# A change to a kernel

A Trainium2 kernel in Tile. Each change is traced through the code before it is run; then its result is given, and at the end why.

## The inputs

From the reference program:

~~~python
D_MODEL = 1024
BATCH = 1
SEQ = 128
DEPTH = 1
DEC_BATCH = 1
DEC_SEQ = 1024
PAST_LEN = 128
GRID_W = 64
POS_THETA = 10000.0
EPS = 1e-6
N_MOD = 6
A_GROUPS = 4
A_GROUP_DIM = 128
A_WIDTH = A_GROUPS * A_GROUP_DIM
CHUNK_MLP = 128
H_B = 4
DK = 128
DV = 128
QK_WIDTH = H_B * DK
V_WIDTH = H_B * DV
CHUNK_REC = 32
IN_SPLITS = (A_WIDTH, A_WIDTH, QK_WIDTH, QK_WIDTH, QK_WIDTH, V_WIDTH, V_WIDTH, D_MODEL, D_MODEL)
IN_WIDTH = A_WIDTH * 2 + QK_WIDTH * 3 + V_WIDTH * 2 + D_MODEL * 2
PEER_HEADS = 8
N_KEYS = 128
N_EXPERTS = N_KEYS * N_KEYS
PEER_TOPK = 16
PEER_QHALF = 128
PEER_QDIM = 2 * PEER_QHALF
PEER_BLOCK = 128
kernel_name = "hybrid_gmlp_hgrn2_peer_diffusion_step"
_first_inputs = setup_inputs
_narrow_inputs = setup_inputs
~~~

The reference program's inputs, by name, type and shape:

~~~text
x_prompt: float32 [1, 128, 1024]
x_sample: float32 [1, 1024, 1024]
state_hgrn: float32 [1, 1, 2, 4, 128, 128]
c: float32 [1, 1024]
c_ctx: float32 [1024]
w_ada: float32 [1, 1024, 6144]
b_ada: float32 [1, 6144]
norm1_g: float32 [1, 1024]
w_in: float32 [1, 1024, 5632]
sgu_norm_g: float32 [1, 512]
w_spatial: float32 [1, 4, 128, 128]
b_spatial: float32 [1, 4, 128]
hgrn_lb: float32 [2, 2, 512]
hgrn_norm_g: float32 [1, 4, 128]
w_proj_a: float32 [1, 512, 1024]
w_proj_b: float32 [1, 512, 1024]
w_out: float32 [1, 1024, 1024]
norm2_g: float32 [1, 1024]
peer_w_q: float32 [1, 1024, 2048]
peer_sub_keys: float32 [1, 8, 2, 128, 128]
peer_u: float32 [1, 16384, 1024]
peer_v: float32 [1, 16384, 1024]
final_norm_g: float32 [1024]
~~~

## The kernel

This version passes the check below. Parts that the changes do not touch are left out, as marked.

~~~python
from collections import deque
from contextlib import ExitStack
import numpy as np
import concourse.bass as bass
import concourse.tile as tile
from concourse import mybir
from concourse._compat import with_exitstack
F32 = mybir.dt.float32
F32R = mybir.dt.float32r
F16 = mybir.dt.float16
U8 = mybir.dt.uint8
U32 = mybir.dt.uint32
I32 = mybir.dt.int32
AF = mybir.ActivationFunctionType
OP = mybir.AluOpType
AX = mybir.AxisListType
D = 1024
NT = 9
NS = 8
EPS = 1e-6
CF = {}
NGR = 4
RATE = (2, 2, 1, 3, 7)
OFFS = [0, 16, 24, 29, 33, 36, 38, 40] + list(range(42, 50))
LENS = [16, 8, 5, 4, 3, 2, 2, 2] + [1] * 8
NC_ = 50
TB = 32
OT = 8
GI = 4
U_ZI, U_HG, U_GR = 0, 4, 16
GATHER = [0, 1, 2, 3]
DENSE = [5, 6, 7, 8, 4]
ND = len(DENSE)
TD = 128 * ND
RES = 3
ROT = ND - RES
@with_exitstack
def hybrid_kernel(ctx, tc, x_all, pos, c2t, w_ada, b_ada, wst, wspt, bsp, lbraw, vecs, fng, skt, state,
                  ut, urow, vrow, masks, ident_d, small, y_p, y_s, ns):
    nc = tc.nc
    V, A, P, G = nc.vector, nc.scalar, nc.tensor, nc.gpsimd
    consts = ctx.enter_context(tc.tile_pool(name="consts", bufs=1, side="left"))
    dram = ctx.enter_context(tc.tile_pool(name="dram", bufs=1, space=bass.MemoryType.DRAM))
    psum = ctx.enter_context(tc.tile_pool(name="psum", bufs=1, space=bass.MemoryType.PSUM))
    def pmm(name="pmm"):
        return psum.tile([128, 512], F32, name=name, tag="mm", bufs=6)
    def ptp(name="ptp"):
        return psum.tile([128, 512], F32, name=name, tag="tp", bufs=2)
    xs_d = dram.tile([NT, 128, D], F32, name="xs_d")
    x1_d = dram.tile([NT, 128, D], F32, name="x1_d")
    gate_d = dram.tile([4, D], F32, name="gate_d")
    G_d = dram.tile([TD // TB, 128, 128, TB], F32, name="G_d")
    hT_d = dram.tile([2, 128, 8, 512], F32, name="hT_d")
    h2T_d = dram.tile([2, 128, 8, TD], F32, name="h2T_d")
    mg_d = [dram.tile([2, 128, 8, 512], F32, name=f"mg_d{g}") for g in range(2)]
    o_d = dram.tile([NT, 128, 512], F32, name="o_d")
    h2r_d = dram.tile([NT, 128, D], F32, name="h2r_d")
    ident = consts.tile([128, 128], F32, name="ident")
    nc.sync.dma_start(ident, ident_d)
    nhalf = consts.tile([128, 16], F32, name="nhalf")
    V.memset(nhalf, -0.5)
    vec = consts.tile([128, 24], F32, name="vec")
    nc.sync.dma_start(vec, vecs)
    modT = consts.tile([128, 4, 8, 2], F32, name="modT")
    aT = consts.tile([128, 2, 8, 2], F32, name="aT")
    oss = consts.tile([128, NT, 4], F32, name="oss")
    hgh = consts.tile([128, 4], F32, name="hgh")
    V.tensor_scalar(hgh, vec[:, 20:24], 0.5, None, op0=OP.mult)
    lb = consts.tile([128, 3, 8], F32, name="lb")
    def rstd_of(pool, ss, n, k=1):
        r = pool.tile([128, k], F32, name="rstd", tag=f"rstd{k}", bufs=4)
        G.tensor_scalar(r, ss, 1.0 / n, EPS, op0=OP.mult, op1=OP.add)
        G.tensor_tensor(r, r, nhalf[:, 0:k], op=OP.pow)
        return r
    def split(src, H, L):
        A.activation(H, src, AF.Copy)
        V.tensor_tensor(out=L, in0=src, in1=H.bitcast(F32), op=OP.subtract)
    def mmx(ps, a, b, first, last):
        if len(a) == 1:
            P.matmul(ps, a[0], b[0], start=first, stop=last)
        else:
            P.matmul(ps, a[0], b[0], start=first, stop=False)
            P.matmul(ps, a[0], b[1], start=False, stop=False)
            P.matmul(ps, a[1], b[0], start=False, stop=last)
    def cut(parts, *ix):
        return [p[ix] for p in parts]
    def rap(t, off, dims):
        a = t[:]
        return bass.AP(tensor=a.tensor, offset=a.offset + off, ap=[list(a.ap[0])] + dims)
    ph1 = ExitStack()
    wp = ph1.enter_context(tc.tile_pool(name="wp", bufs=2, side="right"))
    def load_unit(src):
        raw = wp.tile([128, 1024], F32, name="wraw", bufs=3)
        nc.sync.dma_start(raw, src)
        return raw
    choose_q, gather_q = deque(), deque()
    def advance(q, n):
        while q and n > 0:
            try:
                next(q[0])
                n -= 1
            except StopIteration:
                q.popleft()
    rate = {"choose": 0, "gather": 0}
    def unit(u, native=False):
        advance(choose_q, rate["choose"])
        advance(gather_q, rate["gather"])
        raw = load_unit(wst[u])
        if native:
            return [raw]
        H = wp.tile([128, 1024], F32R, name="wH", bufs=2)
        L = wp.tile([128, 1024], F32R, name="wL", bufs=2)
        split(raw, H, L)
        return [H, L]
    p0 = ph1.enter_context(tc.tile_pool(name="p0", bufs=1, side="right"))
    c2 = p0.tile([128, 8, 2], F32, name="c2")
    nc.sync.dma_start(c2, c2t)
    cth = p0.tile([128, 8, 2], F32, name="cth")
    A.activation(cth, c2, AF.Tanh, scale=0.5)
    sc2 = p0.tile([128, 8, 2], F32, name="sc2")
    V.scalar_tensor_tensor(sc2, cth, 1.0, c2, op0=OP.add, op1=OP.mult)
    V.tensor_scalar(sc2, sc2, 0.5, None, op0=OP.mult)
    kinds = {0: ("T", 0), 1: ("T", 1), 2: ("G", 0), 3: ("T", 2), 4: ("T", 3), 5: ("G", 1)}
    def ada(m):
        for half in range(2):
# ... lines 126 to 133 left out
            bt = p0.tile([2, 512], F32, name="bt", bufs=1)
# ... lines 135 to 150 left out
    def norm_T(pool, xn, which, cnd, parts, back=None, to_dram=None):
        n = len(xn)
        T = n * 128
        for k in range(8):
# ... lines 155 to 159 left out
            else:
                full = pool.tile([128, 512], F32, name="full", tag="h512", bufs=CF['h512'])
            A.activation(full[:, 0:T], pt[:, 0:T], AF.Identity, scale=aT[:, which, k, cnd:cnd + 1],
                         bias=modT[:, 2 * which, k, cnd:cnd + 1])
            if to_dram is not None:
                z2 = [pool.tile([128, 512], F32R, name="z" + z, bufs=2) for z in "HL"]
# ... lines 166 to 172 left out
    def norm_rows(pool, x):
        ss = pool.tile([128, 1], F32, name="ss", bufs=4)
        sqj = pool.tile([128, D], F16, name="sqj", tag="sqj", bufs=1)
        A.activation(sqj, x, AF.Square, accum_out=ss)
        r = rstd_of(pool, ss, D)
        A.activation(x, x, AF.Copy, scale=r)
        return x
    def norm1(pool, tiles, parts, to_dram=None):
        xn = []
        for t in tiles:
            x = pool.tile([128, D], F32, name="x", tag="row4", bufs=CF['row4'])
            nc.sync.dma_start(x, x_all[t])
            if t > 0:
                pe = pool.tile([128, D], F32, name="pe", bufs=2)
                nc.sync.dma_start(pe, pos[t - 1])
                V.tensor_tensor(out=x, in0=x, in1=pe, op=OP.add)
                nc.sync.dma_start(xs_d[t], x)
            xn.append(norm_rows(pool, x))
        norm_T(pool, xn, 0, 0 if tiles[0] == 0 else 1, parts, to_dram=to_dram)
    def proj_rows(u0, opd, n, evac, native, half=None):
        ps = [pmm("prow") for _ in range(n)]
        for u in range(4):
            w = unit(u0 + u, native)
            o = [opd(2 * u), opd(2 * u + 1)]
            for i in range(n):
                for kk in range(2):
                    k = 2 * u + kk
                    mmx(ps[i], cut(o[kk], slice(None), slice(i * 128, (i + 1) * 128)),
                        cut(w, slice(None), slice(kk * 512, (kk + 1) * 512)), k == 0, k == 7)
        for i in range(n):
            evac(i, ps[i])
    def projT(ps, w, opd, nk=8, w0=0):
        for k in range(nk):
            mmx(ps, cut(w, slice(None), slice((w0 + k) * 128, (w0 + k + 1) * 128)), opd(k), k == 0, k == nk - 1)
    def hgrn(pool, blocks, proj, vsrc, states):
        NB = len(blocks)
        NTOK = NB * 128
        K2 = pool.tile([128, 2, NTOK], F32, name="K2")
        Q2 = pool.tile([128, 2, NTOK], F32, name="Q2")
        F2 = pool.tile([128, 2, NTOK], F32, name="F2")
        q = pool.tile([128, NTOK], F32, name="q")
        T2 = pool.tile([128, 2, NTOK // 2], F32, name="T2")
        for j in range(3):
            def ev(ps, s, h, j=j):
                if j == 0:
                    A.activation(q[:, s], ps, AF.Copy)
                else:
                    d = j - 1
                    ix = d * 4 + h
                    A.activation(F2[:, d, s], ps, AF.Tanh, scale=0.5)
                    V.tensor_scalar(F2[:, d, s], F2[:, d, s], lb[:, 1, ix:ix + 1], lb[:, 2, ix:ix + 1],
                                    op0=OP.mult, op1=OP.add)
                    V.tensor_scalar(K2[:, d, s], F2[:, d, s], -1.0, 1.0, op0=OP.mult, op1=OP.add)
                    V.tensor_tensor(out=Q2[:, 1 - d, s], in0=q[:, s], in1=F2[:, d, s], op=OP.mult)
            proj(j, ev)
        sets = [(b, min(4, NB - b)) for b in range(0, NB, 4)]
        ST = pool.tile([128, NB, 128], F32, name="ST", bufs=1)
# ... lines 230 to 239 left out
        for lev in range(7):
            w = 1 << lev
            Kc = pool.tile([128, NTOK], F32, name="Kc", bufs=1)
# ... lines 243 to 269 left out
        S = None
        if states is not None:
            h = blocks[0][1]
            S = [pool.tile([128, NB, 128], F32, name=f"S{d}") for d in range(2)]
            nc.sync.dma_start(S[0][:, 0, :], state[0, h])
            nc.sync.dma_start(S[1][:, NB - 1, :], state[1, h])
        for d in range(2):
# ... lines 277 to 280 left out
            for b0 in range(0, len(order), 4):
# ... lines 282 to 286 left out
                kn = pool.tile([128, 512], F32, name="kn", tag="kn", bufs=2)
# ... lines 288 to 292 left out
                if S is None:
                    sn = pool.tile([128, 512], F32, name="kn", tag="kn", bufs=2)
                    A.activation(sn[:, :n * 128], pu[:, :n * 128], AF.Copy)
                    for i, b in enumerate(ts4):
                        nc.sync.dma_start(ns[d, blocks[b][1]], sn[:, i * 128:(i + 1) * 128])
                else:
                    for i, b in enumerate(ts4):
                        V.scalar_tensor_tensor(S[d][:, b + 1 - 2 * d, :], S[d][:, b, :],
                                               F2[:, d, T128 + b:T128 + b + 1], pu[:, i * 128:(i + 1) * 128],
                                               op0=OP.mult, op1=OP.add)
        for b0, n in sets:
            po = ptp("po")
            for i in range(n):
                b = b0 + i
                o = po[:, i * 128:(i + 1) * 128]
                ts = slice(b * 128, (b + 1) * 128)
                P.matmul(o, ST[:, b, :], vsrc(*blocks[b]), start=True, stop=(S is None))
                if S is not None:
                    P.matmul(o, Q2[:, 1, ts], S[0][:, b, :], start=False, stop=False)
                    P.matmul(o, Q2[:, 0, ts], S[1][:, b, :], start=False, stop=True)
            osb = pool.tile([128, 512], F32, name="kn", tag="kn", bufs=2)
            A.activation(osb[:, :n * 128], po[:, :n * 128], AF.Copy)
            for i in range(n):
                t, h = blocks[b0 + i]
                sqj = pool.tile([128, 128], F16, name="osq", bufs=1)
                A.activation(sqj, osb[:, i * 128:(i + 1) * 128], AF.Square, accum_out=oss[:, t, h:h + 1])
                nc.sync.dma_start(o_d[t][:, h * 128:(h + 1) * 128], osb[:, i * 128:(i + 1) * 128])
    C = {}
    def top16(gp, s, v_, i_, n):
        V.max(v_[:, 0:8], s)
        V.max_index(i_[:, 0:8], v_[:, 0:8], s)
        m = gp.tile([128, 128], F32, name="mrep", bufs=2)
        V.match_replace(m[:, :n], v_[:, 0:8], s, -3.0e38)
        V.max(v_[:, 8:16], m[:, :n])
        V.max_index(i_[:, 8:16], v_[:, 8:16], m[:, :n])
    def combine(gp, t, tv, ti):
        cand = gp.tile([128, 8, NC_], F32, name="cand", bufs=1)
# ... lines 330 to 333 left out
        V.tensor_tensor(out=cand[:, :, 42:50], in0=tv[:, :, 0, 8:16],
                        in1=tv[:, :, 1, 0:1].to_broadcast([128, 8, 8]), op=OP.add)
        cv = gp.tile([128, 8, 16], F32, name="cv", bufs=1)
        cp = gp.tile([128, 8, 16], U32, name="cp", bufs=1)
        for h in range(8):
            if h % 2 == 0:
                yield
            top16(gp, cand[:, h, :], cv[:, h, :], cp[:, h, :], NC_)
        yield
        itf = gp.tile([128, 8, 2, 16], F16, name="itf", bufs=1)
        V.tensor_copy(itf, ti)
        pf = gp.tile([128, 8, 16], F16, name="pf", bufs=1)
        V.tensor_copy(pf, cp)
        res = gp.tile([128, 3, 128], F32, name="res", bufs=1)
        r3 = lambda x: x.rearrange("p (a b) -> p a b", a=8)
        cp8 = gp.tile([128, 2, 8, 16, 16], F16, name="cp8", tag="c8", bufs=1)
        cmp_, prod = cp8[:, 0], cp8[:, 1]
        SH = [128, 8, 16, 16]
        hk = lambda x: x[:, :, None, :].to_broadcast(SH)
        lp = lambda x: x[:, :, :, None].to_broadcast(SH)
        cst = lambda x: x[:, None].to_broadcast(SH)
        def tree(dst):
            for n in (8, 4, 2):
                V.tensor_tensor(out=prod[:, :, 0:n, :], in0=prod[:, :, 0:n, :], in1=prod[:, :, n:2 * n, :],
                                op=OP.add)
            V.tensor_tensor(out=dst, in0=prod[:, :, 0, :], in1=prod[:, :, 1, :], op=OP.add)
        V.tensor_tensor(out=cmp_, in0=hk(pf), in1=cst(C["coff"]), op=OP.is_ge)
        di = gp.tile([128, 8, 16], F16, name="di", bufs=1)
        V.tensor_tensor(out=di[:, :, 0:15], in0=itf[:, :, 0, 1:16], in1=itf[:, :, 0, 0:15], op=OP.subtract)
        V.memset(di[:, :, 15:16], 0.0)
        V.tensor_tensor(out=prod, in0=cmp_, in1=lp(di), op=OP.mult)
        yield
        tree(r3(res[:, 0]))
        V.tensor_tensor(out=r3(res[:, 0]), in0=r3(res[:, 0]),
                        in1=itf[:, :, 0, 0:1].to_broadcast([128, 8, 16]), op=OP.add)
        yield
        V.tensor_tensor(out=prod, in0=cmp_, in1=cst(C["clen"]), op=OP.mult)
        ro = gp.tile([128, 8, 16], F16, name="ro", bufs=1)
        tree(ro)
        V.tensor_tensor(out=pf, in0=pf, in1=ro, op=OP.subtract)
        yield
        V.tensor_tensor(out=cmp_, in0=hk(pf), in1=cst(C["cj"]), op=OP.is_equal)
        V.tensor_tensor(out=prod, in0=cmp_, in1=lp(itf[:, :, 1, :]), op=OP.mult)
        yield
        tree(r3(res[:, 1]))
        ex = gp.tile([128, 8, 16], F32, name="ex", bufs=1)
        V.tensor_tensor(out=ex, in0=cv, in1=cv[:, :, 0:1].to_broadcast([128, 8, 16]), op=OP.subtract)
        A.activation(ex, ex, AF.Exp)
        sm = gp.tile([128, 8], F32, name="sm", bufs=1)
        V.tensor_reduce(out=sm, in_=ex, axis=AX.X, op=OP.add)
        V.reciprocal(sm, sm)
        V.tensor_tensor(out=r3(res[:, 2]), in0=ex, in1=sm[:, :, None].to_broadcast([128, 8, 16]), op=OP.mult)
        yield
        if t in GATHER:
            ga = gat.tile([128, 128], F32, name=f"ga{t}")
            V.tensor_copy(ga, res[:, 2])
            ix = gat.tile([128, 128], I32, name=f"ix{t}")
            V.scalar_tensor_tensor(ix, res[:, 0], 128.0, res[:, 1], op0=OP.mult, op1=OP.add)
            gather_q.append(gather(t, ga, ix))
        else:
            pt = ptp("pidx")
            for a in range(3):
                P.transpose(pt[:, a * 128:(a + 1) * 128], res[:, a, :], ident)
            rt = gp.tile([128, 4, 128], F16, name="rt", bufs=4)
            V.tensor_copy(rt[:, 0:2].rearrange("p a b -> p (a b)"), pt[:, 0:256])
            gs = gp.tile([128, 128], F32, name="gs", bufs=1)
            V.tensor_scalar(gs, pt[:, 256:384], 16384.0, None, op0=OP.mult)
            V.tensor_copy(rt[:, 2], gs)
            V.tensor_tensor(out=rt[:, 3], in0=gs, in1=rt[:, 2], op=OP.subtract)
            choose_q.append(build_G(gp, DENSE.index(t), rt))
    def build_G(gp, i, rt):
        SH = [128, 128, OT]
        tk = lambda x: x[:, None, :].to_broadcast(SH)
        for b in range(128 // TB):
            Gs = [gp.tile([128, 64, TB], F32, name="Gs", tag="b8", bufs=4) for _ in range(2)]
            for q8 in range(TB // OT):
                oh = gp.tile([128, 4, 128, OT], F16, name="oh", tag="c8", bufs=1)
                t8 = slice(b * TB + q8 * OT, b * TB + (q8 + 1) * OT)
                yield
                V.tensor_tensor(out=oh[:, 0], in0=C["iota8"], in1=tk(rt[:, 1, t8]), op=OP.is_equal)
                V.tensor_tensor(out=oh[:, 1], in0=C["iota8"], in1=tk(rt[:, 0, t8]), op=OP.is_equal)
                V.tensor_tensor(out=oh[:, 2], in0=oh[:, 1], in1=tk(rt[:, 2, t8]), op=OP.mult)
                V.tensor_tensor(out=oh[:, 3], in0=oh[:, 1], in1=tk(rt[:, 3, t8]), op=OP.mult)
                for q4 in range(OT // 4):
                    pg = ptp("pG")
                    for tt in range(4):
                        for a in range(2):
                            P.matmul(pg[:, tt * 128:(tt + 1) * 128], oh[:, 0, :, q4 * 4 + tt],
                                     oh[:, 2 + a, :, q4 * 4 + tt], start=(a == 0), stop=(a == 1))
                    c = q8 * OT + q4 * 4
                    for z in range(2):
                        A.activation(Gs[z][:, :, c:c + 4].rearrange("p i t -> p t i"),
                                     pg.rearrange("p (t i) -> p t i", t=4)[:, :, z * 64:(z + 1) * 64],
                                     AF.Copy, scale=1.0 / 16384)
            for z in range(2):
                nc.sync.dma_start(G_d[i * (128 // TB) + b][:, z * 64:(z + 1) * 64, :], Gs[z])
    def group(gp, tiles, hpar, mgd, native):
        n = len(tiles)
        T = n * 128
        cnd = 0 if tiles[0] == 0 else 1
        opd_h = lambda k: cut(hpar, slice(None), k, slice(0, T))
        def h512(name):
            return gp.tile([128, 512], F32, name=name, tag="h512", bufs=CF['h512'])
        def newy(name):
            if native:
                return [gp.tile([128, 4, 128], F32, name=name, tag="y4", bufs=2)]
            return [gp.tile([128, 4, 512], F32R, name=name + z, tag="b8", bufs=4) for z in "HL"]
        def dest(parts, c):
            return parts[0][:, c, :] if native else h512("full")[:, 0:T]
        def finish(full, parts, c):
            if not native:
                split(full, parts[0][:, c, :], parts[1][:, c, :])
        orst = rstd_of(gp, oss[:, tiles[0]:tiles[0] + n].rearrange("p a b -> p (a b)"), 128, n * 4)
        yb = newy("yb")
        ybr = []
        def ev_zg(i, ps):
            t = tiles[i]
            th = h512("th")
            A.activation(th, ps, AF.Tanh, scale=0.5)
            V.scalar_tensor_tensor(th, th, 1.0, ps, op0=OP.add, op1=OP.mult)
            onf = gp.tile([128, 512], F32, name="on", bufs=2)
            nc.sync.dma_start(onf, o_d[t])
            on = onf.rearrange("p (a b) -> p a b", a=4)
            for c in range(4):
                V.scalar_tensor_tensor(th[:, c * 128:(c + 1) * 128], on[:, c], orst[:, i * 4 + c:i * 4 + c + 1],
                                       th[:, c * 128:(c + 1) * 128], op0=OP.mult, op1=OP.mult)
            ybr.append(th.rearrange("p (a b) -> p a b", a=4))
        u = U_GR
        proj_rows(u, opd_h, n, ev_zg, native)
        for c in range(4):
            pt = ptp("pyb")
            for i in range(n):
                P.transpose(pt[:, i * 128:(i + 1) * 128], ybr[i][:, c, :], ident)
            full = dest(yb, c)
            A.activation(full, pt[:, :T], AF.Copy, scale=hgh[:, c:c + 1])
            finish(full, yb, c)
        vr = []
        def ev_zv(i, ps):
            gv = h512("gv")
            A.activation(gv, ps, AF.Gelu_apprx_tanh)
            ss = gp.tile([128, 1], F32, name="ss", bufs=4)
            sqj = gp.tile([128, D], F16, name="sqj", tag="sqj", bufs=1)
            A.activation(sqj[:, 0:512], gv, AF.Square, accum_out=ss)
            r = rstd_of(gp, ss, 512)
            A.activation(gv, gv, AF.Copy, scale=r)
            vr.append(gv)
        proj_rows(u + 4, opd_h, n, ev_zv, native)
        ya = newy("ya")
# ... lines 482 to 498 left out
        if native:
            mg = [gp.tile([128, 8, 128], F32, name="mgp")]
        for j in range(8):
# ... lines 502 to 510 left out
            for b, y in enumerate((ya, yb)):
                ps = pmm("ppab")
                projT(ps[:, :T], w, lambda k: cut(y, slice(None), k, slice(0, T)), nk=4, w0=4 * b)
                V.scalar_tensor_tensor(gs[b][:, :T], gs[b][:, :T], 1.0, ps[:, :T], op0=OP.add, op1=OP.mult)
            if native:
                V.tensor_tensor(out=mg[0][:, j, :], in0=gs[0][:, :T], in1=gs[1][:, :T], op=OP.add)
            else:
                V.tensor_tensor(out=gs[0], in0=gs[0], in1=gs[1], op=OP.add)
                for z in range(2):
                    mz = gp.tile([128, 512], F32R, name="mz", tag="h512", bufs=CF['h512'])
                    if z == 0:
                        mH = mz
                        A.activation(mz, gs[0], AF.Copy)
                    else:
                        V.tensor_tensor(out=mz, in0=gs[0], in1=mH.bitcast(F32), op=OP.subtract)
                    nc.sync.dma_start(mgd[z][:, j, :], mz.bitcast(F32))
        xr = []
        for i in range(n):
            x = gp.tile([128, D], F32, name="xr", tag="row4", bufs=CF['row4'])
            nc.sync.dma_start(x, (x_all if tiles[i] == 0 else xs_d)[tiles[i]])
            xr.append(x)
        for half in range(2):
            s = slice(half * 512, half * 512 + 512)
            gt1 = gp.tile([128, 512], F32, name="gate1", bufs=1)
            nc.sync.dma_start(gt1, gate_d[cnd:cnd + 1, s].to_broadcast([128, 512]))
            V.tensor_scalar(gt1, gt1, 0.5, None, op0=OP.mult)
            cur = {}
            def opd_m(k):
                if native:
                    return [mg[0][:, k, :]]
                if k % 2 == 0:
                    mt = gp.tile([128, 2, 2, 512], F32R, name="mt", tag="b8", bufs=4)
                    G.dma_start(mt, mgd[:, :, k:k + 2, :].rearrange("z p k t -> p z k t"))
                    cur["m"] = mt
                return [cur["m"][:, 0, k % 2, :], cur["m"][:, 1, k % 2, :]]
            def ev_o(i, ps, s=s, gt1=gt1):
                tmp = h512("otmp")
                V.tensor_tensor(out=tmp, in0=ps, in1=gt1, op=OP.mult)
                V.tensor_tensor(out=xr[i][:, s], in0=xr[i][:, s], in1=tmp, op=OP.add)
            proj_rows(u + 36 + 4 * half, opd_m, n, ev_o, native)
        xn = []
        for i in range(n):
            nc.sync.dma_start(x1_d[tiles[i]], xr[i])
            xn.append(norm_rows(gp, xr[i]))
        if native:
            h2 = [gp.tile([128, 8, 128], F32, name="h2p")]
        else:
            h2 = [[gp.tile([128, 4, 512], F32R, name="h2" + z, tag="b8", bufs=4) for _ in range(2)] for z in "HL"]
            class Two:
                def __init__(self, a):
                    self.a = a
                def __getitem__(self, ix):
                    p, k, t = ix
                    return self.a[k // 4][p, k % 4, t]
            h2 = [Two(a) for a in h2]
        gl = [i for i in range(n) if tiles[i] in GATHER]
        def back(k, full):
            m = len(gl)
            pb = ptp("pback")
            for a, i in enumerate(gl):
                P.transpose(pb[:, a * 128:(a + 1) * 128], full[:, i * 128:(i + 1) * 128], ident)
            hb = h512("hb")
            A.activation(hb[:, :m * 128], pb[:, :m * 128], AF.Copy)
            for a, i in enumerate(gl):
                nc.sync.dma_start(h2r_d[tiles[i]][:, k * 128:(k + 1) * 128], hb[:, a * 128:(a + 1) * 128])
        norm_T(gp, xn, 1, cnd, h2, back if gl else None)
        for i in range(n):
            if tiles[i] in DENSE:
                c0 = DENSE.index(tiles[i]) * 128
                for z in range(2):
                    for kh in range(2):
                        nc.sync.dma_start(h2T_d[z][:, kh * 4:kh * 4 + 4, c0:c0 + 128],
                                          h2[z].a[kh][:, :, i * 128:(i + 1) * 128].bitcast(F32))
        tv = [gp.tile([128, 8, 2, 16], F32, name="tv", bufs=n) for _ in range(n)]
        ti = [gp.tile([128, 8, 2, 16], U32, name="ti", bufs=n) for _ in range(n)]
        opd_q = lambda k: cut(h2, slice(None), k, slice(0, T))
        for b in range(16):
            w = unit(u + 44 + b, native)
            skb = gp.tile([128, 128], F32, name="skb", bufs=2)
# ... lines 590 to 592 left out
            qs = h512("qs")
            A.activation(qs[:, :T], ps[:, :T], AF.Copy)
            pss = ptp("psc")
            for i in range(n):
                P.matmul(pss[:, i * 128:(i + 1) * 128], qs[:, i * 128:(i + 1) * 128], skb, start=True, stop=True)
            for i in range(n):
                top16(gp, pss[:, i * 128:(i + 1) * 128], tv[i][:, b // 2, b % 2, :], ti[i][:, b // 2, b % 2, :], 128)
        for i in sorted(range(n), key=lambda i: tiles[i] in GATHER):
            choose_q.append(combine(gp, tiles[i], tv[i], ti[i]))
    def gather(t, ga, ix):
        cnd = 0 if t == 0 else 1
        row = lambda name: gat.tile([128, D], F32, name=name, tag="grow", bufs=NGR)
        h2r = gat.tile([128, D], F32, name="h2r", bufs=1)
        nc.sync.dma_start(h2r, h2r_d[t])
        acc = gat.tile([128, D], F32, name="acc", bufs=1)
        for h in range(8):
            dots = gat.tile([128, 16], F32, name="dots", bufs=2)
            for k in range(16):
                ur = row("gu")
                c = h * 16 + k
                G.indirect_dma_start(out=ur, out_offset=None, in_=urow,
                                     in_offset=bass.IndirectOffsetOnAxis(ap=ix[:, c:c + 1], axis=0))
                jk = gat.tile([128, D], F16, name="jk", bufs=1)
                V.scalar_tensor_tensor(jk, ur, 1.0, h2r, op0=OP.mult, op1=OP.mult, accum_out=dots[:, k:k + 1])
                yield
            act = gat.tile([128, 16], F32, name="act", bufs=2)
            A.activation(act, dots, AF.Gelu_apprx_tanh)
            V.tensor_tensor(out=act, in0=act, in1=ga[:, h * 16:(h + 1) * 16], op=OP.mult)
            for k in range(16):
                vr = row("gv")
                c = h * 16 + k
                G.indirect_dma_start(out=vr, out_offset=None, in_=vrow,
                                     in_offset=bass.IndirectOffsetOnAxis(ap=ix[:, c:c + 1], axis=0))
                if c == 0:
                    V.tensor_scalar(acc, vr, act[:, 0:1], None, op0=OP.mult)
                else:
                    V.scalar_tensor_tensor(acc, vr, act[:, k:k + 1], acc, op0=OP.mult, op1=OP.add)
                yield
        gt2 = row("gt2")
        nc.sync.dma_start(gt2, gate_d[2 + cnd:3 + cnd, :].to_broadcast([128, D]))
        fg = row("fg")
        nc.sync.dma_start(fg, fng[None].to_broadcast([128, D]))
        final(gat, t, acc, [acc], row("x1"), gt2, fg)
    def final(pool, t, dst, src, x1, gt2, fg):
# ... lines 637 to 641 left out
        V.tensor_tensor(out=dst, in0=dst, in1=x1, op=OP.add)
        ss = pool.tile([128, 1], F32, name="ss", bufs=2)
        jk = pool.tile([128, D], F16, name="jk", bufs=1)
        A.activation(jk, dst, AF.Square, accum_out=ss)
        r = rstd_of(pool, ss, D)
        V.scalar_tensor_tensor(dst, dst, r, fg, op0=OP.mult, op1=OP.mult)
# ... lines 648 to 651 left out
    bigl = ctx.enter_context(tc.tile_pool(name="bigl", bufs=1, side="left"))
    def bigpair(name, T):
        r = [bigl.tile([128, 8, TD], F32R, name=name + z, tag="big" + z, bufs=1) for z in "HL"]
        return [x[:, :, 0:T] for x in r]
    lbr = p0.tile([128, 2, 8], F32, name="lbr")
    nc.sync.dma_start(lbr, lbraw)
    lbm = p0.tile([128, 8], F32, name="lbm")
    V.tensor_tensor(out=lbm, in0=lbr[:, 0], in1=lbr[:, 1], op=OP.max)
    lbe = p0.tile([128, 2, 8], F32, name="lbe")
    V.tensor_tensor(out=lbe, in0=lbr, in1=lbm[:, None, :].to_broadcast([128, 2, 8]), op=OP.subtract)
    A.activation(lbe, lbe, AF.Exp)
    V.tensor_tensor(out=lbm, in0=lbe[:, 0], in1=lbe[:, 1], op=OP.add)
    V.reciprocal(lbm, lbm)
    V.tensor_tensor(out=lb[:, 0], in0=lbe[:, 0], in1=lbm, op=OP.mult)
    V.tensor_scalar(lb[:, 1], lb[:, 0], -0.5, 0.5, op0=OP.mult, op1=OP.add)
    V.tensor_scalar(lb[:, 2], lb[:, 0], 0.5, 0.5, op0=OP.mult, op1=OP.add)
    def consts_of(gp, masks_too, iota):
        r = {}
        if masks_too:
            r["mk"] = gp.tile([128, 8, 128], U8, name="mk")
            for z in range(2):
                mk32 = gp.tile([128, 4, 128], I32, name="mk32", tag="kn", bufs=2)
                nc.sync.dma_start(mk32, masks[:, 4 * z:4 * z + 4, :])
                V.tensor_copy(r["mk"][:, 4 * z:4 * z + 4, :], mk32)
        if iota is not None:
            r["wsp"] = gp.tile([128, 4, 128], F32, name="wsp")
            nc.sync.dma_start(r["wsp"], wspt)
            r["bsb"] = gp.tile([128, 4, 128], F32, name="bsb")
            nc.sync.dma_start(r["bsb"], bsp[None].to_broadcast([128, 4, 128]))
            cs3 = gp.tile([128, 3, 16, 16], F16, name="cs3")
            sm33 = gp.tile([128, 1024], F32, name="sm33", tag="row4", bufs=CF['row4'])
            nc.sync.dma_start(sm33[:, 0:768], small[:, 1024:1792])
            V.tensor_copy(cs3.rearrange("p a b c -> p (a b c)"), sm33[:, 0:768])
            r["coff"], r["clen"], r["cj"] = cs3[:, 0], cs3[:, 1], cs3[:, 2]
        if iota:
            r["iota8"] = gp.tile([128, 128, OT], F16, name="iota8")
            sm32 = gp.tile([128, 1024], F32, name="sm32", tag="row4", bufs=CF['row4'])
            nc.sync.dma_start(sm32, small[:, 0:1024])
            V.tensor_copy(r["iota8"].rearrange("p a b -> p (a b)"), sm32)
        return r
    GA, GB = [5, 6, 7, 8], [1, 2, 3, 4]
    phh = ExitStack()
    h2p = phh.enter_context(tc.tile_pool(name="hTB", bufs=1, side="right"))
    pc = ExitStack()
    pcp = pc.enter_context(tc.tile_pool(name="pcp", bufs=1, side="right"))
    hTp = [pcp.tile([128, 8, 128], F32, name="hTp")]
    hTA = bigpair("hTA", 512)
    CF.update(h512=2, row4=5)
    with tc.tile_pool(name="p1", bufs=1, side="left") as p1:
        norm1(p1, [0], hTp)
        norm1(p1, GA, hTA)
        norm1(p1, GB, None, hT_d)
    gat = ctx.enter_context(tc.tile_pool(name="gat", bufs=1, side="left"))
    hTB = [h2p.tile([128, 8, 512], F32R, name="hTB" + z) for z in "HL"]
    for z in range(2):
        G.dma_start(hTB[z], hT_d[z])
    vp = pcp.tile([128, 512], F32, name="vp")
    with tc.tile_pool(name="php", bufs=1, side="right") as hp:
        C.update(consts_of(hp, True, None))
        def ev_vp(i, ps):
            A.activation(vp, ps, AF.Copy)
        proj_rows(U_ZI, lambda k: [hTp[0][:, k, :]], 1, ev_vp, True)
        def proj_p(j, ev):
            for h in range(4):
                w = unit(U_HG + h * 3 + j, True)
                ps = pmm("php")
                projT(ps[:, 0:128], w, lambda k: [hTp[0][:, k, :]])
                ev(ps[:, 0:128], slice(h * 128, (h + 1) * 128), h)
        hgrn(hp, [(0, h) for h in range(4)], proj_p, lambda t, h: vp[:, h * 128:(h + 1) * 128], None)
    CF.update(h512=5, row4=2)
    with tc.tile_pool(name="pgp", bufs=1, side="right") as hp:
# ... lines 723 to 729 left out
    rate.update(gather=RATE[0])
    hp = phh.enter_context(tc.tile_pool(name="hp", bufs=1, side="right"))
    C.update(consts_of(hp, True, None))
    vall = hp.tile([128, NS, 512], F32, name="vall")
    for g in range(2):
        def ev_v(i, ps, g=g):
            A.activation(vall[:, (1 - g) * 4 + i, :], ps, AF.Copy)
        proj_rows(U_ZI, lambda k, g=g: cut(hTs[g], slice(None), k), 4, ev_v, False)
    for h in range(4):
        def proj_s(j, ev, h=h):
            w = unit(U_HG + h * 3 + j)
            for g in range(2):
                ps = pmm("ph")
                projT(ps, w, lambda k, g=g: cut(hTs[g], slice(None), k))
                ev(ps, slice((1 - g) * 512, (2 - g) * 512), h)
        hgrn(hp, [(t, h) for t in range(1, 9)], proj_s, lambda t, h: vall[:, t - 1, h * 128:(h + 1) * 128], True)
    phh.close()
    CF.update(h512=6, row4=4)
    gp = phg.enter_context(tc.tile_pool(name="gp", bufs=1, side="right"))
    C.update(consts_of(gp, False, True))
    rate.update(gather=RATE[1])
    group(gp, GA, hTA, mg_d[0], False)
    hTBr = bigpair("hTBr", 512)
    for z in range(2):
        G.dma_start(hTBr[z], hT_d[z])
    rate.update(gather=RATE[2], choose=RATE[3])
    group(gp, GB, hTBr, mg_d[1], False)
    rate.update(choose=0, gather=0)
    h2D = bigpair("h2D", TD)
    for z in range(2):
        G.dma_start(h2D[z], h2T_d[z])
    advance(choose_q, 1000)
    phg.close()
    ph1.close()
    dp = ctx.enter_context(tc.tile_pool(name="dp", bufs=1, side="right"))
    HS = TD // 2
    po = [[pmm("pout") for _ in range(2)] for _ in range(RES)]
    accd = [dp.tile([128, D], F32, name=f"accd{i}") for i in range(ROT)]
    vt = vrow.rearrange("(e p) d -> e p d", p=128)
    def out_res(e, aH, aL, vH, vL):
        for i in range(RES):
            t = slice(i * 128, (i + 1) * 128)
            for n in range(2):
                s = slice(n * 512, n * 512 + 512)
                mmx(po[i][n], [aH[:, t], aL[:, t]], [vH[:, s], vL[:, s]], e == 0, e == 127)
    def out_rot(e, grp):
        for i in range(ROT):
            t = slice((RES + i) * 128, (RES + i + 1) * 128)
            for n in range(2):
                s = slice(n * 512, n * 512 + 512)
                pr = ptp("prot")
                for m, (aH, aL, vH, vL) in enumerate(grp):
                    mmx(pr, [aH[:, t], aL[:, t]], [vH[:, s], vL[:, s]], m == 0, m == len(grp) - 1)
                if e < GI:
                    V.tensor_copy(accd[i][:, s], pr)
                else:
                    V.tensor_tensor(out=accd[i][:, s], in0=accd[i][:, s], in1=pr, op=OP.add)
    pend = None
    grp = []
    for e in range(128):
        advance(gather_q, RATE[4])
        if e % GI == 0:
            Gt = dp.tile([128, TD // TB, GI, TB], F32, name="Gt", bufs=2)
            nc.sync.dma_start(Gt.rearrange("p b i t -> p b (i t)"),
                              G_d.rearrange("b p i t -> p b (i t)")[:, :, e * TB:(e + GI) * TB])
        ur = dp.tile([128, 1024], F32, name="ur", tag="raw", bufs=3)
        nc.sync.dma_start(ur, ut[e])
        vr = dp.tile([128, 1024], F32, name="vr", tag="raw", bufs=3)
        nc.sync.dma_start(vr, vt[e])
        uH = dp.tile([128, 1024], F32R, name="uH", bufs=2)
        uL = dp.tile([128, 1024], F32R, name="uL", bufs=2)
        split(ur, uH, uL)
        vH = dp.tile([128, 1024], F32R, name="vH", bufs=GI)
        vL = dp.tile([128, 1024], F32R, name="vL", bufs=GI)
        split(vr, vH, vL)
        a = dp.tile([128, TD], F32, name="a", bufs=2)
        for hs in range(2):
            ph = ptp("pH")
            projT(ph[:, :HS], [uH, uL], lambda k: cut(h2D, slice(None), k, slice(hs * HS, (hs + 1) * HS)))
            A.activation(a[:, hs * HS:(hs + 1) * HS], ph[:, :HS], AF.Gelu_apprx_tanh)
        a3 = a.rearrange("p (b t) -> p b t", t=TB)
        V.tensor_tensor(out=a3, in0=a3, in1=Gt[:, :, e % GI, :], op=OP.mult)
        aH = dp.tile([128, TD], F32R, name="aH", bufs=GI + 1)
        aL = dp.tile([128, TD], F32R, name="aL", bufs=GI + 1)
        split(a, aH, aL)
        if pend is not None:
            out_res(*pend)
        pend = (e, aH, aL, vH, vL)
        grp.append((aH, aL, vH, vL))
        if len(grp) == GI:
            out_res(*pend)
            pend = None
            out_rot(e, grp)
            grp = []
    gt2 = dp.tile([128, D], F32, name="gt2d")
    nc.sync.dma_start(gt2, gate_d[3:4, :].to_broadcast([128, D]))
    fgd = dp.tile([128, D], F32, name="fgd")
    nc.sync.dma_start(fgd, fng[None].to_broadcast([128, D]))
    for i in range(ND):
        dst = accd[i - RES] if i >= RES else dp.tile([128, D], F32, name="ftmp", bufs=1)
        x1 = dp.tile([128, D], F32, name="x1", tag="raw", bufs=3)
        final(dp, DENSE[i], dst, po[i] if i < RES else [dst], x1, gt2, fgd)
    advance(gather_q, 10000)
def _pos_table(n):
    r = np.repeat(np.arange(n // 64, dtype=np.float32), 64)
    col = np.tile(np.arange(64, dtype=np.float32), n // 64)
    omega = (1.0 / (10000.0 ** (np.arange(256, dtype=np.float64) / 256))).astype(np.float32)
    ar, ac = r[:, None] * omega, col[:, None] * omega
    return np.concatenate([np.sin(ar), np.cos(ar), np.sin(ac), np.cos(ac)], axis=-1).astype(np.float32)
def _masks():
    s = np.arange(128)[:, None]
    t = np.arange(128)[None, :]
    m = np.zeros((128, 8, 128), np.int32)
    for lev in range(7):
        w = 1 << lev
        m[:, lev] = (s // (2 * w) == t // (2 * w)) & (s // w != t // w)
    return m
def _layout(ins):
    f = lambda n: np.ascontiguousarray(np.asarray(ins[n], dtype=np.float32))
    def tu(w, c0):
        k = w.shape[0] // 128
        return w[:, c0:c0 + 128].reshape(k, 128, 128).transpose(1, 0, 2)
    def nu(w, c0):
        b = w[:, c0:c0 + 512].reshape(-1, 2, 128, 512).transpose(0, 2, 1, 3)
        return [x for x in b]
# ... lines 855 to 870 left out
    for b in range(16):
        units.append(tu(wq, b * 128))
    a = {}
    a["x_all"] = np.concatenate([f("x_prompt")[0], f("x_sample")[0]], axis=0).reshape(NT, 128, D)
    a["pos"] = _pos_table(1024).reshape(8, 128, D)
    a["c2t"] = np.stack([f("c_ctx"), f("c")[0]]).reshape(2, 8, 128).transpose(2, 1, 0)
    wa = f("w_ada")[0]
    a["w_ada"] = np.stack([x.reshape(128, 1024) for nb in range(12) for x in nu(wa, nb * 512)])
    a["b_ada"] = f("b_ada")[0]
    a["wst"] = np.stack([x.reshape(128, 1024) for x in units])
    a["wspt"] = f("w_spatial")[0].transpose(2, 0, 1)
    a["bsp"] = f("b_spatial")[0]
    a["lbraw"] = f("hgrn_lb").reshape(2, 8, 128).transpose(2, 0, 1)
    a["vecs"] = np.concatenate([f("norm1_g")[0].reshape(8, 128), f("norm2_g")[0].reshape(8, 128),
                                f("sgu_norm_g")[0].reshape(4, 128), f("hgrn_norm_g")[0].reshape(4, 128)]).T
    a["fng"] = f("final_norm_g")
# ... lines 887 to 891 left out
    a["masks"] = _masks()
    a["ident_d"] = np.eye(128, dtype=np.float32)
    sm = np.zeros((128, 1792), np.float32)
    sm[:, 0:1024] = np.repeat(np.arange(128), OT)
    sm[:, 1024:1280] = np.repeat(OFFS[1:] + [1000], 16)
    sm[:, 1280:1536] = np.repeat(LENS[:15] + [0], 16)
    sm[:, 1536:1792] = np.repeat(np.arange(16), 16)
    a["small"] = sm
    return {k: np.ascontiguousarray(v) for k, v in a.items()}
_OUTS = [((128, D), "float32"), ((8, 128, D), "float32"), ((2, 4, 128, 128), "float32")]
def kernel(**inputs):
# ... lines 903 to 907 left out
    for name, a in _layout(inputs).items():
        arrays[f"in_{name}_dram"] = a
        args.append(nc.dram_tensor(f"in_{name}_dram", a.shape, mybir.dt.from_np(a.dtype),
                                   kind="ExternalInput").ap())
    for i, (shape, dtype) in enumerate(_OUTS):
        dt = mybir.dt.from_np(np.dtype(dtype))
        args.append(nc.dram_tensor(f"out_{i}_dram", shape, dt, kind="ExternalOutput").ap())
    with _tile.TileContext(nc) as tc:
# ... lines 916 to 920 left out
~~~

## The check

Each version is built for the chip and then run in the instruction-level simulator with its race detector on. The run must end, and the outputs must be finite and agree with the reference within bounds. A version can fail by a data race, a semaphore race, a deadlock, NaN or inf, wrong values, a read of memory that it has not written, or a refusal by the build. The simulator fills memory that was never written with NaN and refuses most reads of bytes that still belong to an earlier tile. Tile gives a tile its slot at its first write; tiles of one tag take their slots in the order in which the code first writes them, while other ready work may be reordered; a deadlock over slots is found when the kernel is built. The race detector takes semaphore waits and drains, with what follows from them, as order. Queue order serves between TensorE's matmuls and transposes, except in the row-tile case below; on another engine it does not order a compute instruction's write after an earlier compute instruction's read, whatever the distance. It also counts as data races, when nothing orders them, two engines on one PSUM bank and 32-partition quadrant, reads included; two matmuls from different row tiles of one tiling mode into one bank and quadrant; and two Pool instructions in which different Q7 cores both read or both write the same 16 partitions, the cores being counted from each operand's start partition. A wait on an engine's compute instruction covers its earlier compute instructions. Most reads of SBUF or PSUM bytes last written under another tensor's name are refused, padding included.

## Change 1, to the kernel above

~~~diff
--- before.py
+++ after.py
@@ -20,16 +20,16 @@
 EPS = 1e-6
 CF = {}
 NGR = 4
-RATE = (2, 2, 1, 3, 7)
+RATE = (2, 2, 2, 2, 6, 3)
 OFFS = [0, 16, 24, 29, 33, 36, 38, 40] + list(range(42, 50))
 LENS = [16, 8, 5, 4, 3, 2, 2, 2] + [1] * 8
 NC_ = 50
 TB = 32
-OT = 8
+OT = 4
 GI = 4
 U_ZI, U_HG, U_GR = 0, 4, 16
-GATHER = [0, 1, 2, 3]
-DENSE = [5, 6, 7, 8, 4]
+GATHER = [0, 5, 1, 2]
+DENSE = [6, 7, 8, 3, 4]
 ND = len(DENSE)
 TD = 128 * ND
 RES = 3
@@ -93,7 +93,7 @@
         raw = wp.tile([128, 1024], F32, name="wraw", bufs=3)
         nc.sync.dma_start(raw, src)
         return raw
-    choose_q, gather_q = deque(), deque()
+    choose_q, build_q, gather_q = deque(), deque(), deque()
     def advance(q, n):
         while q and n > 0:
             try:
@@ -101,10 +101,12 @@
                 n -= 1
             except StopIteration:
                 q.popleft()
-    rate = {"choose": 0, "gather": 0}
+    rate = {"choose": 0, "build": 0, "gather": 0}
+    def tick():
+        advance(choose_q if choose_q else build_q, rate["choose" if choose_q else "build"])
+        advance(gather_q, rate["gather"])
     def unit(u, native=False):
-        advance(choose_q, rate["choose"])
-        advance(gather_q, rate["gather"])
+        tick()
         raw = load_unit(wst[u])
         if native:
             return [raw]
@@ -318,6 +320,7 @@
                 A.activation(sqj, osb[:, i * 128:(i + 1) * 128], AF.Square, accum_out=oss[:, t, h:h + 1])
                 nc.sync.dma_start(o_d[t][:, h * 128:(h + 1) * 128], osb[:, i * 128:(i + 1) * 128])
     C = {}
+    GA, GB = [5, 6, 7, 8], [1, 2, 3, 4]
     def top16(gp, s, v_, i_, n):
         V.max(v_[:, 0:8], s)
         V.max_index(i_[:, 0:8], v_[:, 0:8], s)
@@ -346,8 +349,8 @@
         V.tensor_copy(pf, cp)
         res = gp.tile([128, 3, 128], F32, name="res", bufs=1)
         r3 = lambda x: x.rearrange("p (a b) -> p a b", a=8)
-        cp8 = gp.tile([128, 2, 8, 16, 16], F16, name="cp8", tag="c8", bufs=1)
-        cmp_, prod = cp8[:, 0], cp8[:, 1]
+        cmp_ = gp.tile([128, 8, 16, 16], F16, name="cmp", tag="c4", bufs=3)
+        prod = gp.tile([128, 8, 16, 16], F16, name="prod", tag="c4", bufs=3)
         SH = [128, 8, 16, 16]
         hk = lambda x: x[:, :, None, :].to_broadcast(SH)
         lp = lambda x: x[:, :, :, None].to_broadcast(SH)
@@ -400,33 +403,41 @@
             V.tensor_scalar(gs, pt[:, 256:384], 16384.0, None, op0=OP.mult)
             V.tensor_copy(rt[:, 2], gs)
             V.tensor_tensor(out=rt[:, 3], in0=gs, in1=rt[:, 2], op=OP.subtract)
-            choose_q.append(build_G(gp, DENSE.index(t), rt))
+            build_q.append(build_G(gp, DENSE.index(t), rt))
     def build_G(gp, i, rt):
         SH = [128, 128, OT]
         tk = lambda x: x[:, None, :].to_broadcast(SH)
-        for b in range(128 // TB):
-            Gs = [gp.tile([128, 64, TB], F32, name="Gs", tag="b8", bufs=4) for _ in range(2)]
-            for q8 in range(TB // OT):
-                oh = gp.tile([128, 4, 128, OT], F16, name="oh", tag="c8", bufs=1)
-                t8 = slice(b * TB + q8 * OT, b * TB + (q8 + 1) * OT)
-                yield
-                V.tensor_tensor(out=oh[:, 0], in0=C["iota8"], in1=tk(rt[:, 1, t8]), op=OP.is_equal)
-                V.tensor_tensor(out=oh[:, 1], in0=C["iota8"], in1=tk(rt[:, 0, t8]), op=OP.is_equal)
-                V.tensor_tensor(out=oh[:, 2], in0=oh[:, 1], in1=tk(rt[:, 2, t8]), op=OP.mult)
-                V.tensor_tensor(out=oh[:, 3], in0=oh[:, 1], in1=tk(rt[:, 3, t8]), op=OP.mult)
-                for q4 in range(OT // 4):
-                    pg = ptp("pG")
-                    for tt in range(4):
-                        for a in range(2):
-                            P.matmul(pg[:, tt * 128:(tt + 1) * 128], oh[:, 0, :, q4 * 4 + tt],
-                                     oh[:, 2 + a, :, q4 * 4 + tt], start=(a == 0), stop=(a == 1))
-                    c = q8 * OT + q4 * 4
+        def one_hots(t0):
+            oh = gp.tile([128, 4, 128, OT], F16, name="oh", tag="c4", bufs=3)
+            ts = slice(t0, t0 + OT)
+            V.tensor_tensor(out=oh[:, 0], in0=C["iota"], in1=tk(rt[:, 1, ts]), op=OP.is_equal)
+            V.tensor_tensor(out=oh[:, 1], in0=C["iota"], in1=tk(rt[:, 0, ts]), op=OP.is_equal)
+            V.tensor_tensor(out=oh[:, 2], in0=oh[:, 1], in1=tk(rt[:, 2, ts]), op=OP.mult)
+            V.tensor_tensor(out=oh[:, 3], in0=oh[:, 1], in1=tk(rt[:, 3, ts]), op=OP.mult)
+            return oh
+        ahead = deque()
+        for t0 in range(0, 128 + 2 * OT, OT):
+            if t0 < 128:
+                ahead.append(one_hots(t0))
+            if t0 >= 2 * OT:
+                oh = ahead.popleft()
+                tc0 = (t0 - 2 * OT) % TB
+                if tc0 == 0:
+                    Gs = [gp.tile([128, 64, TB], F32, name="Gs", tag="b8", bufs=4) for _ in range(2)]
+                pg = ptp("pG")
+                for tt in range(OT):
+                    for a in range(2):
+                        P.matmul(pg[:, tt * 128:(tt + 1) * 128], oh[:, 0, :, tt], oh[:, 2 + a, :, tt],
+                                 start=(a == 0), stop=(a == 1))
+                for z in range(2):
+                    A.activation(Gs[z][:, :, tc0:tc0 + OT].rearrange("p i t -> p t i"),
+                                 pg.rearrange("p (t i) -> p t i", t=OT)[:, :, z * 64:(z + 1) * 64],
+                                 AF.Copy, scale=1.0 / 16384)
+                if tc0 == TB - OT:
                     for z in range(2):
-                        A.activation(Gs[z][:, :, c:c + 4].rearrange("p i t -> p t i"),
-                                     pg.rearrange("p (t i) -> p t i", t=4)[:, :, z * 64:(z + 1) * 64],
-                                     AF.Copy, scale=1.0 / 16384)
-            for z in range(2):
-                nc.sync.dma_start(G_d[i * (128 // TB) + b][:, z * 64:(z + 1) * 64, :], Gs[z])
+                        nc.sync.dma_start(G_d[i * (128 // TB) + (t0 - 2 * OT) // TB][:, z * 64:(z + 1) * 64, :],
+                                          Gs[z])
+            yield
     def group(gp, tiles, hpar, mgd, native):
         n = len(tiles)
         T = n * 128
@@ -443,7 +454,7 @@
         def finish(full, parts, c):
             if not native:
                 split(full, parts[0][:, c, :], parts[1][:, c, :])
-        orst = rstd_of(gp, oss[:, tiles[0]:tiles[0] + n].rearrange("p a b -> p (a b)"), 128, n * 4)
+        orst = rstd_of(gp, oss[:, min(tiles):min(tiles) + n].rearrange("p a b -> p (a b)"), 128, n * 4)
         yb = newy("yb")
         ybr = []
         def ev_zg(i, ps):
@@ -455,7 +466,7 @@
             nc.sync.dma_start(onf, o_d[t])
             on = onf.rearrange("p (a b) -> p a b", a=4)
             for c in range(4):
-                V.scalar_tensor_tensor(th[:, c * 128:(c + 1) * 128], on[:, c], orst[:, i * 4 + c:i * 4 + c + 1],
+                V.scalar_tensor_tensor(th[:, c * 128:(c + 1) * 128], on[:, c], orst[:, (t - min(tiles)) * 4 + c:(t - min(tiles)) * 4 + c + 1],
                                        th[:, c * 128:(c + 1) * 128], op0=OP.mult, op1=OP.mult)
             ybr.append(th.rearrange("p (a b) -> p a b", a=4))
         u = U_GR
@@ -531,7 +542,7 @@
             xr.append(x)
         for half in range(2):
             s = slice(half * 512, half * 512 + 512)
-            gt1 = gp.tile([128, 512], F32, name="gate1", bufs=1)
+            gt1 = gp.tile([128, 512], F32, name="gate1", tag="on", bufs=2)
             nc.sync.dma_start(gt1, gate_d[cnd:cnd + 1, s].to_broadcast([128, 512]))
             V.tensor_scalar(gt1, gt1, 0.5, None, op0=OP.mult)
             cur = {}
@@ -597,7 +608,7 @@
                 P.matmul(pss[:, i * 128:(i + 1) * 128], qs[:, i * 128:(i + 1) * 128], skb, start=True, stop=True)
             for i in range(n):
                 top16(gp, pss[:, i * 128:(i + 1) * 128], tv[i][:, b // 2, b % 2, :], ti[i][:, b // 2, b % 2, :], 128)
-        for i in sorted(range(n), key=lambda i: tiles[i] in GATHER):
+        for i in sorted(range(n), key=lambda i: (tiles[i] in GATHER) != (tiles is GA)):
             choose_q.append(combine(gp, tiles[i], tv[i], ti[i]))
     def gather(t, ga, ix):
         cnd = 0 if t == 0 else 1
@@ -684,12 +695,11 @@
             V.tensor_copy(cs3.rearrange("p a b c -> p (a b c)"), sm33[:, 0:768])
             r["coff"], r["clen"], r["cj"] = cs3[:, 0], cs3[:, 1], cs3[:, 2]
         if iota:
-            r["iota8"] = gp.tile([128, 128, OT], F16, name="iota8")
+            r["iota"] = gp.tile([128, 128, OT], F16, name="iota")
             sm32 = gp.tile([128, 1024], F32, name="sm32", tag="row4", bufs=CF['row4'])
-            nc.sync.dma_start(sm32, small[:, 0:1024])
-            V.tensor_copy(r["iota8"].rearrange("p a b -> p (a b)"), sm32)
+            nc.sync.dma_start(sm32[:, 0:128 * OT], small[:, 0:128 * OT])
+            V.tensor_copy(r["iota"].rearrange("p a b -> p (a b)"), sm32[:, 0:128 * OT])
         return r
-    GA, GB = [5, 6, 7, 8], [1, 2, 3, 4]
     phh = ExitStack()
     h2p = phh.enter_context(tc.tile_pool(name="hTB", bufs=1, side="right"))
     pc = ExitStack()
@@ -752,12 +762,16 @@
     hTBr = bigpair("hTBr", 512)
     for z in range(2):
         G.dma_start(hTBr[z], hT_d[z])
-    rate.update(gather=RATE[2], choose=RATE[3])
+    rate.update(gather=RATE[2], choose=RATE[3], build=RATE[5])
     group(gp, GB, hTBr, mg_d[1], False)
-    rate.update(choose=0, gather=0)
+    rate.update(choose=0, gather=0, build=0)
     h2D = bigpair("h2D", TD)
     for z in range(2):
         G.dma_start(h2D[z], h2T_d[z])
+    nd = sum(t in DENSE for t in GB)
+    while len(choose_q) > len(GB) - nd:
+        advance(choose_q, 1)
+    advance(build_q, 1000)
     advance(choose_q, 1000)
     phg.close()
     ph1.close()
@@ -802,7 +816,7 @@
         vH = dp.tile([128, 1024], F32R, name="vH", bufs=GI)
         vL = dp.tile([128, 1024], F32R, name="vL", bufs=GI)
         split(vr, vH, vL)
-        a = dp.tile([128, TD], F32, name="a", bufs=2)
+        a = dp.tile([128, TD], F32, name="a", bufs=3)
         for hs in range(2):
             ph = ptp("pH")
             projT(ph[:, :HS], [uH, uL], lambda k: cut(h2D, slice(None), k, slice(hs * HS, (hs + 1) * HS)))
@@ -892,7 +906,7 @@
     a["masks"] = _masks()
     a["ident_d"] = np.eye(128, dtype=np.float32)
     sm = np.zeros((128, 1792), np.float32)
-    sm[:, 0:1024] = np.repeat(np.arange(128), OT)
+    sm[:, 0:128 * OT] = np.repeat(np.arange(128), OT)
     sm[:, 1024:1280] = np.repeat(OFFS[1:] + [1000], 16)
     sm[:, 1280:1536] = np.repeat(LENS[:15] + [0], 16)
     sm[:, 1536:1792] = np.repeat(np.arange(16), 16)
~~~

### Trace

1. Hunks in order:
 - `RATE` gains a sixth entry: choose 2, build 3, gather 2 then 6. `OT` goes 8 to 4. `GATHER`/`DENSE` swap tiles 3 and 5.
 - A new `build_q` and `tick()`: build advances only while `choose_q` is empty.
 - `GA, GB` move above their uses.
 - `cp8` (tag "c8", bufs 1) becomes `cmp_` and `prod` in tag "c4", bufs 3.
 - `build_G` is rewritten: `oh` in "c4", a two-deep lookahead, `Gs` still in "b8" (bufs 4), `pG` still in "tp" (bufs 2).
 - `orst` is indexed by `min(tiles)`.
 - `gate1` moves to tag "on", bufs 2.
 - The order of the combines changes, `iota` shrinks, the drain after the second group is reordered, `a` gets 3 buffers, and `sm` is filled to `128 * OT`.

2. Constants. With OT = 4, `sm[:, 0:512]` takes 128 values repeated 4 times, which is 512 columns. `sm32[:, 0:512]` is loaded and copied into `iota` [128, 128, 4]. Column p*4+t holds p, as `oh[:, 0, :, tt]` needs. No unwritten column is read. This closes.

3. `orst`. For GA min is 5, for GB min is 1, and both lists are consecutive and ascending, so `(t - min(tiles)) * 4 + c` equals the old `i * 4 + c`. This closes.

4. Space in `gp`. "c4" is 3 × 4096 = 12288 bytes against 8192 before, `iota` loses 1024, and `gate1` loses its own 2048. Net growth is 1024 bytes. `a` grows by 2560 bytes in `dp`. The totals cannot be formed from the printed lines, and the growth is small.

5. `gate1` in "on": the `onf` tiles are all consumed by `ev_zg` before the first `gt1` is written in code, and each `gt1` is released after its own `ev_o` calls. Two slots suffice. This closes.

6. Lookahead of `build_G`. `range(0, 136, 4)` gives 34 trips and 34 yields. Trip 1 makes oh0, trip 2 oh1, trip 3 (t0 = 8) makes oh2 and pops oh0, with `tc0 == 0` opening `Gs`. Trip 34 (t0 = 132) pops the block at 124. There are 32 appends and 32 pops, and the `Gs` pair closes every 8 trips at `tc0 == 28`. The G_d index runs `i * 4 + 0..3`. Values are sound. At most three `oh` tiles are live, matching bufs 3.

7. Question: can a combine take "c4" slots while a build holds two `oh` tiles? Inside `tick()` build runs only with `choose_q` empty, so only the end of the second group matters. The tick count decides. A group calls `unit` at u+0..3, u+4..7, u+36..43 and u+44..59. The indices u+8..35 belong to partly omitted lines. The weights seen there (one unit for `ppab`, with room for two gate units per j) account for all 28. That makes 60 ticks: the out projection at ticks 37 to 44, the q loop at 45 to 60.

8. Steps of the queues in the second group. A combine has 10 printed yields (4 in the h loop, then 6). Four combines give 40 yields at rate 2, ticks 1 to 20. Tick 21 meets StopIteration and empties `choose_q`. By the sort key for GA, tile 5 (gather) comes first, then 6, 7, 8, so `build_q` holds three generators, 102 yields. At rate 3 they take 34 ticks, 22 to 55. The builds are finished before the combines of GB are queued. The suspicion of step 7 closes: `build_q` is empty by then.

9. The same count puts builds inside the q loop. Which "b8" tiles are live there? Before the loop: `h2 = [[gp.tile([128, 4, 512], F32R, name="h2" + z, tag="b8", bufs=4) for _ in range(2)] for z in "HL"]`. These are four tiles, all four slots. They are filled through `norm_T` and read by `opd_q` for every k in every b up to b = 15, so none is released before the last q projection.

10. State at tick 44: 3 × 23 = 69 steps, which is 34 + 34 + 1. The third generator has made one trip and holds no `Gs`. Tick 45, inside `w = unit(u + 44 + b, native)` for b = 0, runs its trips 2, 3 and 4. Trip 3 opens a new `Gs` pair and writes `pG` (t0 = 8). Trip 4 writes a second `pG` (t0 = 12). Both are drained only by `A.activation(Gs[z]...)`.

11. Can `Gs` obtain a slot? Its first write comes after those of all four `h2` tiles in code, and the tag has four slots. It waits for an `h2` release, that is, for the q projection matmuls of b = 15.

12. Can b = 15 run while `Gs` waits? The two `pG` tiles occupy both "tp" slots. After the tick, the body for b = 0 does `pss = ptp("psc")`, also "tp", first written after those two `pG` tiles. It cannot get a slot until an activation into `Gs` drains a `pG`. So `qs` for b = 0 is never released, since `P.matmul(pss..., qs..., skb)` is its reader. "h512" has 6 buffers (`CF.update(h512=6, row4=4)`) and "mm" has 6. At best `qs` fills six slots and the q projection's PSUM tiles fill six more, so b = 12 at the latest finds no `ps`. `skb` with bufs 2 bounds it earlier. The matmuls of b = 15 never issue.

13. The cycle: `Gs` waits for `h2`; `h2` waits for the b = 15 projection; that waits for `qs` and `ps` to be freed; those wait for `psc`; `psc` waits for `pG`; `pG` waits for `Gs`. Reordering other ready work does not help, because tag order fixes `pG` before `psc` and `h2` before `Gs`.

14. Sensitivity to omitted lines: a few more or fewer ticks would shift which trip falls at 45, but a 34-tick build starting after tick 21 still reaches into the 16 ticks of the q loop, and a `Gs` pair opens every 8 trips, under three ticks. Before the change OT was 8, so each build had 16 yields. Four combines and four builds were 40 + 64 = 104 yields at rate 3, done by tick 35, before `h2` was allocated. In the j loop `yb`/`ya` hold "b8" the same way, but the printed j-loop lines use `pmm` only, so those slots free without "tp".

15. Remaining places. The final drain `while len(choose_q) > len(GB) - nd` runs tiles 3 and 4; the pop of 4 also steps the next combine to its first yield, which writes only `cand`. Builds then run with "c4" unheld. A third `a` buffer only loosens reuse. These are sound.

16. Weighing: no race, bad value or unwritten read appeared. The slot cycle of step 13 follows from tag order on every schedule, and is met when the kernel is built. The forecast is a deadlock over the "b8" and "tp" slots in the second group's q loop.

Verdict before the run: it deadlocks (chance of passing: 8 in 100).

### Result

The version deadlocked.

~~~text
DeadlockException: Deadlock detected!
Tile skb_12215 (needed by I-12216, InstDMACopy from kernel.py::601) is waiting for a slot of tag 'skb' (without tag= or offset=, a tile's tag is its name) of pool 'gp' (bufs=2); all of that tag's slots are held by skb_11969, skb_12091.
Tile Gs_11924 (needed by I-11935, InstActivation from kernel.py::433) is waiting for a slot of tag 'b8' of pool 'gp' (bufs=4); all of that tag's slots are held by h2H_11766, h2H_11767, h2L_11768, h2L_11769.
Tile oh_12043 (needed by I-12044, InstTensorTensor from kernel.py::413) is waiting for a slot of tag 'c4' of pool 'gp' (bufs=3); all of that tag's slots are held by oh_11919, oh_11937, oh_12027.
Tile psc_11998 (needed by I-11999, InstMatmult from kernel.py::608) is waiting for a slot of tag 'tp' of pool 'psum' (bufs=2); all of that tag's slots are held by pG_11926, pG_11942.
Tile qs_12762 (needed by I-12763, InstActivation from kernel.py::605) is waiting for a slot of tag 'h512' of pool 'gp' (bufs=6); all of that tag's slots are held by qs_11996, qs_12118, qs_12242, qs_12366, qs_12510, qs_12638.
Tile pq_13382 (needed by I-13383, InstMatmult from kernel.py::82) is waiting for a slot of tag 'mm' of pool 'psum' (bufs=6); all of that tag's slots are held by pq_12737, pq_12861, pq_12989, pq_13113, pq_13229, pq_13305.
Tile wH_13524 (needed by I-13526, InstActivation from kernel.py::76) is waiting for a slot of tag 'wH' (without tag= or offset=, a tile's tag is its name) of pool 'wp' (bufs=2); all of that tag's slots are held by wH_13376, wH_13450.
Tile h2r_26197 (needed by I-26198, InstDMACopy from kernel.py::617) is waiting for a slot of tag 'h2r' (without tag= or offset=, a tile's tag is its name) of pool 'gat' (bufs=1); all of that tag's slots are held by h2r_20316.
If the tiles on a line above must be live at the same time, raise bufs= for their tag or give some of them another tag.
  line 929, in kernel: with _tile.TileContext(nc) as tc:
~~~

## Trying a fix

Steps 9 to 13 found it. Gs_11924 waits on h2H_11766, h2H_11767, h2L_11768 and h2L_11769 in `b8`; psc_11998 waits on pG_11926 and pG_11942; qs_12762, pq_13382 and skb_12215 queue behind. A repair must finish queued builds before `h2` takes its slots.

~~~diff
--- before.py
+++ after.py
@@ -567,4 +567,5 @@
             h2 = [gp.tile([128, 8, 128], F32, name="h2p")]
         else:
+            advance(build_q, 1000)
             h2 = [[gp.tile([128, 4, 512], F32R, name="h2" + z, tag="b8", bufs=4) for _ in range(2)] for z in "HL"]
             class Two:
~~~

By step 10's count 33 build steps remain at tick 44. Draining them before `h2` closes every `Gs` pair and leaves the q loop without `pG`. The finished `mt` tiles free `b8`, and no new storage is taken. `build_q` is empty at this line in the first sample group. The remaining risk is a fault in the later drain or the dense loop that this deadlock hid. Chance of passing: 82 in 100.

The patched version passed the check.

The run confirms that finishing `build_q` before `h2` removes the deadlock, and that no second fault followed; the patched version was not run on a chip. The patch cures the fault, and gives up only the pacing of the leftover builds through the q loop. The forecast's "must" is too strong: the cycle would also be broken by `Gs` tiles in a tag of their own, if the space allows. It drains no combine, so it relies on `choose_q` being empty there. The tick count says so, but that count and the forecast's 33 steps rest on left-out lines.

## Why change 1 failed

The rule, from the check's terms and the message: a tile's slot is given at its first write, in code order within a tag. A generator's work must not wait for a slot of a tag that the surrounding loop keeps full, while that work holds all the slots of another tag that the loop needs in order to free the first. Before the change, by step 14's count, the builds ended by tick 35, before `h2`.

On a chip. The build stops while the instructions are being ordered, so no program exists and nothing reaches a chip.

The trace in hindsight. The forecast of a deadlock was right, and steps 9 to 13 decided it. Step 12's "b = 12 at the latest" holds, but its "`skb` with bufs 2 bounds it earlier" is false: a full `skb` holds up only its own loads and the score matmuls that read them, and the message shows six `qs` and six `pq` held as well. The cycle does not need that clause. Step 7 is false in "account for all 28": one `ppab` unit and two gate units for each of eight j make 24, and the other four must lie in left-out lines. Its 60 ticks hold if each index from u to u+59 is used once. The failing run confirms a build in the q loop, though not the exact tick; the patched version passed with that build finished beforehand.

To carry over. When background generators are re-paced inside a loop, check whether one can still be running while tiles that fill its tag stay live, and whether it then holds another tag, such as a PSUM tag, that the loop needs to release those tiles.
